# A change to a kernel

A Trainium2 kernel in Tile for eight cores. Each change is traced through the code before it is run; then its result is given, and at the end why.

## The inputs

From the reference program:

~~~python
D_MODEL = 1024
BATCH = 1
SEQ = 512
DEPTH = 1
HEAD_DIM = 64
MIX_WIDTH = D_MODEL
FOX_WIDTH = MIX_WIDTH // 2
SB_WIDTH = MIX_WIDTH - FOX_WIDTH
N_FOX_HEADS = FOX_WIDTH // HEAD_DIM
N_SB_HEADS = SB_WIDTH // HEAD_DIM
IN_PROJ_WIDTH = 3 * FOX_WIDTH + 3 * SB_WIDTH + N_FOX_HEADS
Q_BLOCK = 128
N_MEM = 256
N_XATTN_HEADS = 4
XATTN_HEAD_DIM = D_MODEL // N_XATTN_HEADS
N_GROUPS = 4
EXPERTS_PER_GROUP = 4
N_EXPERTS = N_GROUPS * EXPERTS_PER_GROUP
TOP_K_IN_GROUP = 2
D_FF_EXPERT = D_MODEL // 4
EPS = 1e-6
kernel_name = "hymba_fox_stickbreak_hmoe_layer"
_drawn_inputs = setup_float32
def setup_float32(seed: int = 0) -> dict:
    key = jax.random.key(0)
    ks = jax.random.split(key, 24)
    f32 = jnp.float32
    nrm = lambda k, shape, scale: jax.random.normal(k, shape, f32) * scale
    gain = lambda k, shape: 1.0 + 0.02 * jax.random.normal(k, shape, f32)
    L = DEPTH
    return {
        "x": jax.random.normal(ks[0], (BATCH, SEQ, D_MODEL), f32),
        "mem": jax.random.normal(ks[1], (BATCH, N_MEM, D_MODEL), f32),
        "norm_mix": gain(ks[2], (L, D_MODEL)),
        "w_in": nrm(ks[3], (L, D_MODEL, IN_PROJ_WIDTH), D_MODEL ** -0.5),
        "b_forget": 3.0 + 0.5 * jax.random.normal(ks[4], (L, N_FOX_HEADS), f32),
        "norm_fox_out": gain(ks[5], (L, FOX_WIDTH)),
        "norm_sb_out": gain(ks[6], (L, SB_WIDTH)),
        "w_out": nrm(ks[7], (L, MIX_WIDTH, D_MODEL), MIX_WIDTH ** -0.5),
        "norm_xattn": gain(ks[8], (L, D_MODEL)),
        "norm_mem": gain(ks[9], (L, D_MODEL)),
        "w_xq": nrm(ks[10], (L, D_MODEL, D_MODEL), D_MODEL ** -0.5),
        "w_xkv": nrm(ks[11], (L, D_MODEL, 2 * D_MODEL), D_MODEL ** -0.5),
        "w_xo": nrm(ks[12], (L, D_MODEL, D_MODEL), D_MODEL ** -0.5),
        "norm_ffn": gain(ks[13], (L, D_MODEL)),
        "w_router_group": nrm(ks[14], (L, D_MODEL, N_GROUPS), D_MODEL ** -0.5),
        "b_router_group": nrm(ks[15], (L, N_GROUPS), 0.01),
        "w_router_expert": nrm(ks[16], (L, D_MODEL, N_EXPERTS), D_MODEL ** -0.5),
        "b_router_expert": nrm(ks[17], (L, N_EXPERTS), 0.01),
        "w_exp_gate": nrm(ks[18], (L, N_EXPERTS, D_MODEL, D_FF_EXPERT), D_MODEL ** -0.5),
        "w_exp_up": nrm(ks[19], (L, N_EXPERTS, D_MODEL, D_FF_EXPERT), D_MODEL ** -0.5),
        "w_exp_down": nrm(ks[20], (L, N_EXPERTS, D_FF_EXPERT, D_MODEL), D_FF_EXPERT ** -0.5),
        "norm_final": gain(ks[21], (D_MODEL,)),
    }
def setup_float32(seed=0):
    import zlib
    import numpy as np
    out = dict(_drawn_inputs(seed))
    spreads = {}
    factors = {'norm_fox_out': 3.122,
     'norm_sb_out': 3.081,
     'norm_xattn': 8.0,
     'norm_mem': 8.0,
     'norm_ffn': 2.87,
     'b_router_group': 64.0,
     'b_router_expert': 6.866,
     'norm_final': 7.56}
    for name, (base, spread) in spreads.items():
        noise = np.random.default_rng([zlib.crc32(name.encode()), seed]).standard_normal(out[name].shape)
        drawn = base * np.exp(spread * noise) if base else spread * noise
        out[name] = __import__('jax').numpy.asarray(drawn.astype(out[name].dtype))
    for name, factor in factors.items():
        out[name] = (out[name] * factor).astype(out[name].dtype)
    return out
def setup_inputs():
    return {k: jnp.asarray(v).astype(jnp.bfloat16) for k, v in setup_float32(0).items()}
~~~

## The kernel

This version passes the check below. Parts that the changes do not touch are left out, as marked.

~~~python
import contextlib
import numpy as np
import ml_dtypes
import concourse.bass as bass
import concourse.tile as tile
from concourse import mybir
BF = mybir.dt.bfloat16
H16 = mybir.dt.float16
F32 = mybir.dt.float32
FR = mybir.dt.float32r
ACT = mybir.ActivationFunctionType
ALU = mybir.AluOpType
AX = mybir.AxisListType
GROUPS = [list(range(8))]
ALL8 = ("core_a", "core_b", "hbm")
PAIRS = ("core_b", "hbm", "core_a")
EPS = 1e-6
NEG = -1e30
def input_shard_spec():
    return {
        "mem": (None, ALL8, None),
        "b_forget": (None, ALL8),
        "w_xo": (None, ("core_a", "core_b"), None),
        "w_exp_gate": (None, PAIRS, None, None),
        "w_exp_up": (None, PAIRS, None, None),
        "w_exp_down": (None, PAIRS, None, None),
    }
def _tables():
    i = np.arange(128)
    r, c = i[:, None], i[None, :]
    ident = (r == c).astype(np.float32)
    mask_qk = np.where(c > r, NEG, 0.0)
    mask_kq = np.where(r > c, NEG, 0.0)
    mask_sb = np.where(r >= c, NEG, 0.0)
    ones = np.ones((128, 128))
    blk = (r // 64 == c // 64).astype(np.float32)
    tb = np.concatenate([mask_qk, mask_kq, mask_sb, ones, blk], axis=1)
    triu = np.where(r <= c, 1.0, 0.0)
    ntri = np.where(r >= c, -1.0, 0.0)
    tf = np.concatenate([triu, ntri, -ones, ones], axis=1)
    bf = ml_dtypes.bfloat16
    upto = (r <= c)[:64, :64].astype(np.float32)
    slot = np.ones((64, 1)) * (1 + np.arange(64))[None, :]
    ts = np.concatenate([upto, slot], axis=1)
    fold = (r // 2 == c // 2).astype(np.float32)
    return ident.astype(bf), ident.astype(np.float32), tb.astype(bf), tf.astype(np.float32), ts.astype(bf), fold
def kernel(tc, ins, outs):
    nc = tc.nc
    out = outs[0]
    V, S, T, P, Y = nc.vector, nc.scalar, nc.tensor, nc.gpsimd, nc.sync
    idb_d, idf_d, tb_d, tf_d, ts_d, fold_d = (nc.inline_tensor(a, name=n) for a, n in zip(
        _tables(), ("idb_const", "idf_const", "tb_const", "tf_const", "ts_const", "fold_const")))
    ET = mybir.EngineType
    es = contextlib.ExitStack()
    with es:
        cp_ = es.enter_context(tc.sbuf_pool(name="const", bufs=1))
        wp = es.enter_context(tc.sbuf_pool(name="work", bufs=1))
        ps = es.enter_context(tc.psum_pool(name="ps", bufs=8))
        def sb(shape, dt, name, tag=None):
            return wp.tile(shape, dt, name=name, tag=tag or name)
        def cb_(shape, dt, name):
            return cp_.tile(shape, dt, name=name)
        def bank(name, shape=None, dt=F32):
            return ps.tile(shape or [128, 512], dt, name=name, tag="bank")
        @contextlib.contextmanager
        def collective(shared_outs, sems):
            with tc.collective(replica_groups=GROUPS, shared_outs=shared_outs, sems=sems) as cc:
                def send(dst, src, sem, repeat=None, rearrange=None):
                    if repeat:
                        inc = cc.remote_dma_broadcast_einops(dst, src, remote_sem=cc.sems[sem], repeat=repeat)
                    else:
                        inc = cc.remote_dma_broadcast_einops(dst, src, remote_sem=cc.sems[sem], rearrange=rearrange)
                    return lambda: cc.wait_inc(cc.sems[sem], inc, acquire=[dst])
                yield cc, send
        def mm(o, l, r, start, stop=True):
            T.matmul(o, lhsT=l, rhs=r, start=start, stop=stop, skip_group_check=True)
        epst = cb_([128, 1], F32, "epst")
        V.memset(epst[:], EPS)
        def rstd(dst, src, n, name):
            t = sb(list(dst.shape), F32, f"rstd_{name}")
            S.activation(t[:], src, ACT.Ln, scale=1.0 / n, bias=epst[0:dst.shape[0], :])
            S.activation(dst, t[:], ACT.Exp, scale=-0.5)
        LNEXP = "natural_log_exp_and_others"
        es.enter_context(tc.manual_schedule(engines={ET.PE, ET.Activation, ET.DVE, ET.SP}))
        mraw = cb_([32, 1024], BF, "mraw")
        Y.dma_start(out=mraw[:], in_=ins["mem"][0])
        xraw = sb([128, 4, 1024], BF, "xraw")
        for i in range(4):
            Y.dma_start(out=xraw[:, i, :], in_=ins["x"][0, i * 128:(i + 1) * 128, :])
        idb = cb_([128, 128], BF, "idb")
        S.dma_start(out=idb[:], in_=idb_d[:, :])
        ident = idb[:]
        gst0 = cb_([16, 128], BF, "gst0")
        for i, n in enumerate(["norm_mix", "norm_mem"]):
            S.dma_start(out=gst0[i * 8:(i + 1) * 8, :], in_=ins[n][0].rearrange("(k p) -> k p", p=128))
        idf = cb_([128, 128], F32, "idf")
        P.dma_start(out=idf[:], in_=idf_d[:, :])
        identF = idf[:]
        identR = idf[:].bitcast(FR)
        S.preload_act_table_set(LNEXP)
        pid = Y.partition_id()
        w_in = ins["w_in"][0].rearrange("(k p) n -> p k n", p=128)
        wraw = sb([128, 8, 385], BF, "wraw")
        for j, base in enumerate((512, 2048, 0, 1536)):
            Y.dma_start(out=wraw[:, :, j * 64:(j + 1) * 64], in_=w_in[:, :, bass.ds(pid * 64 + base, 64)])
        Y.dma_start(out=wraw[:, :, 384:385], in_=w_in[:, :, bass.ds(pid + 3072, 1)], allow_slow_non_contiguous=True)
        tb = cb_([128, 640], BF, "tb")
        Y.dma_start(out=tb[:], in_=tb_d[:, :])
        mask_qk, mask_kq, mask_sb, ones, blk = (tb[:, i * 128:(i + 1) * 128] for i in range(5))
        for j, base in enumerate((1024, 2560)):
            Y.dma_start(out=wraw[:, :, 256 + j * 64:320 + j * 64], in_=w_in[:, :, bass.ds(pid * 64 + base, 64)])
        w_xkv = ins["w_xkv"][0].rearrange("(k p) n -> p k n", p=128)
        wkv = cb_([128, 8, 384], BF, "wkv")
        Y.dma_start(out=wkv[:, :, 0:128], in_=w_xkv[:, :, bass.ds(pid * 128, 128)])
        tf = cb_([128, 512], F32, "tf")
        Y.dma_start(out=tf[:], in_=tf_d[:, :])
        triu, onesR = tf[:, 0:128].bitcast(FR), tf[:, 384:512].bitcast(FR)
        ntri, nones = (tf[:, i * 128:(i + 1) * 128].bitcast(FR) for i in (1, 2))
        xown = cb_([64, 1024], BF, "xown")
        Y.dma_start(out=xown[:], in_=ins["x"][0, bass.ds(pid * 64, 64), :])
        Y.dma_start(out=wkv[:, :, 128:384], in_=w_xkv[:, :, bass.ds((pid // 2) * 256 + 1024, 256)])
        wxo = cb_([128, 2, 1024], BF, "wxo")
        Y.dma_start(out=wxo[:], in_=ins["w_xo"][0].rearrange("(k p) n -> p k n", p=128))
        wout = cb_([128, 8, 1024], BF, "wout")
        def load_wout():
            for h in range(2):
                Y.dma_start(out=wout[h * 64:h * 64 + 64, :, :], in_=ins["w_out"][0, h * 512:h * 512 + 512, :].rearrange("(k p) n -> p k n", p=64))
        gstage = cb_([32, 128], BF, "gstage")
        for i, n in enumerate(["norm_xattn", "norm_ffn"]):
            P.dma_start(out=gstage[i * 8:(i + 1) * 8, :], in_=ins[n][0].rearrange("(k p) -> k p", p=128))
        P.dma_start(out=gstage[16:24, :], in_=ins["norm_final"].rearrange("(k p) -> k p", p=128))
        P.dma_start(out=gstage[24:32, 0:64], in_=ins["norm_fox_out"][0].rearrange("(k p) -> k p", p=64))
        P.dma_start(out=gstage[24:32, 64:128], in_=ins["norm_sb_out"][0].rearrange("(k p) -> k p", p=64))
        bfr = cb_([128, 1], BF, "bfr")
        P.dma_start(out=bfr[:], in_=ins["b_forget"][:, :].to_broadcast([128, 1]))
        va = sb([128, 4, 128], F32, "va")
        vb = sb([128, 4, 128], F32, "vb")
        junk = sb([128, 1024], BF, "junk")
        junk2 = sb([128, 1024], BF, "junk2")
        msq = sb([32, 1024], BF, "msq")
        ssx = sb([128, 4], F32, "ssx")
        ssm = sb([32, 1], F32, "ssm")
        rsm = sb([32, 1], F32, "rsm")
        ms = sb([32, 1024], F32, "ms")
        qxz = sb([128, 8, 128], H16, "qxz")
        wz = cb_([128, 512], BF, "wz")
        V.memset(wz[:], 0.0)
        kk32 = sb([128, 512], F32, "kk")
        kb32 = sb([128, 512], F32, "kb")
        V.memset(kk32[64:128, :], 0.0)
        V.memset(kb32[0:64, :], 0.0)
        kk, kb_ = kk32[:].bitcast(FR), kb32[:].bitcast(FR)
        V.tensor_tensor_reduce(msq[:], mraw[:], mraw[:], 1.0, 0.0, ALU.mult, ALU.add, ssm[:])
        def keep_warm(n):
            warm = bank("warm")
            for _ in range(n):
                mm(warm[:], wz[:, 0:128], wz[:], True)
        keep_warm(9)
        g0p = bank("g0p", [128, 16], BF)
        T.transpose(g0p[:], gst0[:], ident[0:16, 0:16])
        g_mm = cb_([128, 16], F32, "g_mm")
        V.memset(va[:], 1.0)
        V.memset(vb[:], 0.0)
# ... lines 164 to 168 left out
        S.activation(junk[:], xraw[:, 3, :], ACT.Square, accum_out=ssx[:, 3:4])
        uT = sb([128, 8, 512], FR, "uT", "big16")
        tps = [bank(f"tp{b}", [128, 2, 512], BF) for b in range(4)]
        def x_transposes(i):
            for k in range(8):
                T.transpose(tps[k // 2][:, k % 2, i * 128:(i + 1) * 128], xraw[:, i, k * 128:(k + 1) * 128], ident)
# ... lines 175 to 178 left out
        keep_warm(3)
        V.tensor_tensor_reduce(junk2[:], xraw[:, 2, :], xraw[:, 2, :], 1.0, 0.0, ALU.mult, ALU.add, ssx[:, 2:3])
        V.tensor_scalar(ms[:], mraw[:], rsm[:], None, op0=ALU.mult)
        mtp = bank("mtp", [128, 8, 32])
        for k in range(8):
            T.transpose(mtp[:, k, :], ms[:, k * 128:(k + 1) * 128], identF[0:32, 0:32])
        rsx = sb([128, 4], F32, "rsx")
        rsxh = sb([128, 2, 4], BF, "rsxh")
        def evict(k):
            S.activation(uT[:, k, :], tps[k // 2][:, k % 2, :], ACT.Copy, scale=g_mix[:, k:k + 1])
            V.tensor_scalar(uT[:, 4 + k, :], tps[2 + k // 2][:, k % 2, :], g_mix[:, 4 + k:5 + k], None, op0=ALU.mult)
        evict(0)
        rstd(rsx[:], ssx[:], 1024, "x")
        evict(1)
        V.tensor_copy(rsxh[:, 0], rsx[:])
        V.tensor_tensor(rsxh[:, 1], rsx[:], rsxh[:, 0], op=ALU.subtract)
        evict(2)
        evict(3)
        m32 = sb([128, 8, 32], F32, "m32")
        V.tensor_tensor(m32[:], mtp[:], g_mem.unsqueeze(2).to_broadcast([128, 8, 32]), op=ALU.mult)
        wf = sb([128, 8, 385], FR, "wf", "w12")
        for j in range(4):
            P.tensor_copy(wf[:, :, j * 64:(j + 1) * 64], wraw[:, :, j * 64:(j + 1) * 64])
        P.tensor_copy(wf[:, :, 384:385], wraw[:, :, 384:385])
        P.tensor_copy(wf[:, :, 256:384], wraw[:, :, 256:384])
        P.memset(qxz[:], 0.0)
        mhl = sb([128, 8, 2, 32], H16, "mhl")
        P.tensor_copy(mhl[:, :, 0, :], m32[:])
        P.tensor_tensor(mhl[:, :, 1, :], m32[:], mhl[:, :, 0, :], op=ALU.subtract)
        mnT = sb([128, 8, 8, 2, 32], H16, "mnT", "t8a")
        mnTv = mnT[:].rearrange("p r k h t -> p r (k h t)")
        with collective([mnTv], 1) as (cc, send):
            send(mnTv, mhl[:].rearrange("p k h t -> p (k h t)"), 0, repeat="R p f -> S p R f")()
        half = P.partition_id() % 2
        mnh = sb([128, 8, 128], H16, "mnh")
        P.tensor_copy(mnh[:].rearrange("p k (r t) -> p k r t", r=4),
                      mnT[:, bass.ds(half * 4, 4), :, 0, :].rearrange("p r k t -> p k r t"))
        KO = (0, 4, 1, 5, 2, 6, 3, 7)
        def proj(p, c0, c1, n0=0, n1=8):
            for n_ in range(n0, n1):
                k = KO[n_]
                mm(p, wf[:, k, c0:c1], uT[:, k, :], n_ == 0, n_ == 7)
        qq = sb([128, 512], FR, "qq")
        vT = sb([128, 512], FR, "vT")
        fz = sb([128, 4], FR, "fz")
        fzx = sb([128, 4], FR, "fzx")
        V.memset(fzx[:].bitcast(F32), 0.0)
        pk, pq = bank("pk"), bank("pq")
        rsp = bank("rsp")
        proj(pk[:], 0, 128, 0, 4)
        for t in range(2):
            for i in range(4):
                mm(rsp[:, i * 128:(i + 1) * 128], rsxh[:, t, i:i + 1].to_broadcast([128, 128]), ident, t == 0 and i == 0)
        proj(pk[:], 0, 128, 4, 8)
        proj(pq[:], 128, 256)
        rsb = sb([128, 512], F32, "rsb")
        S.copy(rsb[:], rsp[:])
        S.preload_act_table(ACT.Softplus)
        V.scalar_tensor_tensor(kb_[64:128, :], pk[64:128, :], 0.125, rsb[64:128, :], ALU.mult, ALU.mult)
        V.scalar_tensor_tensor(kk[0:64, :], pk[0:64, :], 0.125, rsb[0:64, :], ALU.mult, ALU.mult)
        bneg = sb([128, 1], F32, "bneg")
        V.tensor_scalar(bneg[:], bfr[:], -1.0, None, op0=ALU.mult)
        V.tensor_tensor(qq[:], pq[:], rsb[:], op=ALU.mult)
        V.tensor_copy(wout[0:1, 0, 0:1], qq[0:1, 0:1])
        load_wout()
        pf_ = bank("pf_", [1, 512])
        proj(pf_[:], 384, 385)
        frow = sb([1, 512], F32, "frow")
        S.copy(frow[:], pf_[:])
        z0, z1, z2 = bank("z0"), bank("z1"), bank("z2")
        zt = [z0[:, 0:512], z1[:, 0:384], z2[:, 0:256], z1[:, 384:512]]
        spz = sb([128, 1280], FR, "spz")
        off = [0, 512, 896, 1152]
        spv = [spz[:, off[i]:off[i] + 512 - 128 * i] for i in range(4)]
        def z_mm(kb):
            mm(zt[kb], kb_[:, kb * 128:(kb + 1) * 128], qq[:, kb * 128:512], kb != 3)
            mm(zt[kb][:, 0:128], ident, mask_sb, False)
        z_mm(0)
        z_mm(1)
        z_mm(3)
        fps = bank("fps", [128, 4])
        for i in range(4):
            T.transpose(fps[:, i:i + 1], frow[:, i * 128:(i + 1) * 128], identF[0:1, 0:1])
        z_mm(2)
        V.tensor_tensor(fz[:], fps[:], rsx[:], op=ALU.mult)
        S.activation(fz[:], fz[:], ACT.Softplus, scale=-1.0, bias=bneg[:])
        S.activation(spv[0], zt[0], ACT.Softplus)
        for kb in (3, 1, 2):
            S.activation(spv[kb], zt[kb], ACT.Softplus)
        S.preload_act_table_set(LNEXP)
        s1a, s1b, s1c = bank("s1a"), bank("s1b"), bank("s1c")
        s1 = [s1b[:, 384:512], s1c[:, 0:256], s1b[:, 0:384], s1a[:, 0:512]]
        SO = (3, 1, 2, 0)
        for i in SO:
            n = (i + 1) * 128
            mm(s1[i], qq[:, i * 128:n], kk[:, 0:n], i != 0)
        for i in SO:
            mm(s1[i][:, i * 128:(i + 1) * 128], ident, mask_qk, False)
        Kf = sb([128, 8, 2, 256], H16, "Kf", "xraw")
        og = sb([128, 8, 64], F32, "og")
        VWf = sb([128, 8, 2, 512], H16, "VWf", "big16")
        Kfv = Kf[:].rearrange("p r h f -> p r (h f)")
        VWfv = VWf[:].rearrange("p r h f -> p r (h f)")
        col_b = collective([Kfv, og[:], VWfv], 3)
        cc, send = col_b.__enter__()
        mx = sb([128, 4], F32, "mx")
        nm = sb([128, 4], BF, "nm")
        pc = bank("pc", [128, 4])
        mm(pc[:], triu, fz[:], True)
        V.tensor_copy(fzx[:, 1:2], fz[:, 0:1])
        for i in (2, 3):
            V.tensor_tensor(fzx[:, i:i + 1], fzx[:, i - 1:i], fz[:, i - 1:i], op=ALU.add)
        mm(pc[:], onesR, fzx[:], False)
        cc_ = sb([128, 4], F32, "cc_")
        V.tensor_copy(cc_[:], pc[:])
        ccd = sb([128, 4, 128], FR, "ccd")
        for j in range(4):
            V.tensor_scalar(ccd[:, j], identF, cc_[:, j:j + 1], None, op0=ALU.mult)
        pv = bank("pv")
        proj(pv[:], 256, 384, 0, 4)
        for i in SO:
            mm(s1[i], onesR, ccd[:, 0:i + 1].rearrange("p j t -> p (j t)"), False)
        proj(pv[:], 256, 384, 4, 8)
        for i in SO:
            V.tensor_reduce(mx[:, i:i + 1], s1[i], axis=AX.X, op=ALU.max)
        V.tensor_scalar(nm[:], mx[:], -1.0, None, op0=ALU.mult)
        V.tensor_tensor(vT[:], pv[:], rsb[:], op=ALU.mult)
        wxq = sb([128, 8, 1024], BF, "wxq")
        def load_wxq(k0, k1):
            Y.dma_start(out=wxq[:, k0:k1], in_=ins["w_xq"][0, k0 * 128:k1 * 128].rearrange("(k p) n -> p k n", p=128))
        V.tensor_copy(wxq[0:1, 0, 0:1], vT[0:1, 0:1])
        for k0 in (0, 2):
            load_wxq(k0, k0 + 2)
        pz = sb([128, 1280], FR, "pz")
        pzv = [pz[:, off[i]:off[i] + 512 - 128 * i] for i in range(4)]
        for kbs in ((3, 1), (2,), (0,)):
            for kb in kbs:
                mm(zt[kb], ntri, spv[kb], False)
                for k2 in range(kb + 1, 4):
                    mm(zt[kb][:, (k2 - kb) * 128:], nones, spv[k2], False)
            for kb in kbs:
                S.activation(pzv[kb], zt[kb], ACT.Exp)
        pf = sb([128, 1280], FR, "pf")
        pfv = [pf[:, off[i]:off[i] + 512 - 128 * i] for i in range(4)]
        s2 = [bank("s2") for _ in range(4)]
        def fox_p(kb):
            n = 512 - 128 * kb
            mm(s2[kb][:, 0:n], kk[:, kb * 128:(kb + 1) * 128], qq[:, kb * 128:512], True)
            mm(s2[kb][:, 0:128], ident, mask_kq, False)
            for i in range(kb, 4):
                mm(s2[kb][:, (i - kb) * 128:(i - kb + 1) * 128], nm[:, i:i + 1].to_broadcast([128, 128]), ident, False)
            S.activation(pfv[kb], s2[kb][:, 0:n], ACT.Exp, bias=cc_[:, kb:kb + 1])
        fox_p(0)
        vtp = bank("vtp", [128, 4, 128])
        for i in range(4):
            mm(vtp[:, i, :], vT[:, i * 128:(i + 1) * 128], identR, i == 0)
        var = va[:].bitcast(FR)
        vbr = vb[:].bitcast(FR)
        V.tensor_copy(vb[:, :, 64:128], vtp[:, :, 64:128])
        V.tensor_copy(va[:, :, 0:64], vtp[:, :, 0:64])
        for kb in range(1, 4):
            fox_p(kb)
        oT = sb([128, 8, 64], F32, "oT")
        oTf = oT[:].rearrange("p a b -> p (a b)")
        po = bank("po")
        pob = bank("pob")
        for kb in range(4):
            mm(pob[:, kb * 128:512], vbr[:, kb, :], pzv[kb], kb == 0)
        V.tensor_copy(oTf[64:128, :], pob[64:128, :])
        for kb in range(4):
            mm(po[:, kb * 128:512], var[:, kb, :], pfv[kb], kb == 0)
        rden = sb([64, 512], F32, "rden")
        halves = (slice(0, 256), slice(256, 512))
        for cs in halves:
            S.activation(rden[:, cs], po[64:128, cs], ACT.Ln)
        for cs in halves:
            S.activation(rden[:, cs], rden[:, cs], ACT.Exp, scale=-1.0)
            V.tensor_tensor(oTf[0:64, cs], po[0:64, cs], rden[:, cs], op=ALU.mult)
        wait_o = send(og[:], oT[:], 1, rearrange="R p S t -> S p R t")
        V.tensor_copy(wxq[0:1, 4, 0:1], oTf[0:1, 511:512])
        for k0 in (4, 6):
            load_wxq(k0, k0 + 2)
        wait_o()
        hb = [bank("ha", [128, 4, 64]), bank("hb", [128, 4, 64])]
        def hc(c):
            return hb[c // 4][:, c % 4, :]
        for c in range(8):
            mm(hc(c), xown[:, c * 128:(c + 1) * 128], ident[0:64, 0:64], c % 4 == 0)
        gps = bank("gps", [128, 32], BF)
        G = cb_([128, 32], F32, "G")
        T.transpose(gps[:], gstage[:], ident[0:32, 0:32])
        V.tensor_copy(G[:], gps[:])
        g_xat, g_ffn, g_fin, g_o = (G[:, i * 8:(i + 1) * 8] for i in range(4))
        pvt = bank("pvt", [128, 2, 128])
        for d in range(2):
            for k in range(8):
                mm(pvt[:, d, :], wkv[:, k, 128 + d * 128:256 + d * 128], mnh[:, k, :], d == 0 and k == 0)
        vt = sb([128, 2, 128], H16, "vt")
        V.tensor_copy(vt[:], pvt[:])
        pkm = bank("pkm", [128, 256])
        n_mm = 0
        for k in range(8):
            for t in range(2):
                mm(pkm[:], wkv[:, k, 0:128], mnT[:, :, k, t, :], n_mm == 0)
                n_mm += 1
        khl = sb([128, 2, 256], H16, "khl")
        osq = sb([128, 8, 64], BF, "osq", "rsb")
        S.activation(osq[:, 0:4], og[:, 0:4], ACT.Square)
        V.tensor_tensor(osq[:, 4:8], og[:, 4:8], og[:, 4:8], op=ALU.mult)
        V.tensor_copy(khl[:, 0, :], pkm[:])
        V.tensor_tensor(khl[:, 1, :], pkm[:], khl[:, 0, :], op=ALU.subtract)
        wait_k = send(Kfv, khl[:].rearrange("p h f -> p (h f)"), 0, repeat="R p f -> S p R f")
        wait_k()
        t1 = sb([128, 8, 64], F32, "t1", "kk")
        P.tensor_tensor(t1[:], og[:], g_o.unsqueeze(2).to_broadcast([128, 8, 64]), op=ALU.mult)
        pso = bank("pso", [128, 64])
        for r in range(8):
            mm(pso[:], blk, osq[:, r, :], r == 0)
        rso = sb([128, 64], F32, "rso")
        rstd(rso[:], pso[:], 512, "o")
        vw = sb([128, 2, 512], H16, "vw")
        for j in range(2):
            pvw = bank("pvw")
            for d in range(2):
                mm(pvw[:], vt[:, d, :], wxo[:, d, j * 512:(j + 1) * 512], d == 0)
            S.copy(vw[:, j, :], pvw[:])
        wait_v = send(VWfv, vw[:].rearrange("p h f -> p (h f)"), 2, repeat="R p f -> S p R f")
        wait_v()
        col_b.__exit__(None, None, None)
        wr = cb_([128, 8, 20], BF, "wr")
        rb = cb_([64, 20], BF, "rb")
        wg = cb_([128, 2, 8, 256], BF, "wg")
        wu = cb_([128, 2, 8, 256], BF, "wu")
        wd = cb_([128, 2, 2, 1024], BF, "wd")
        rsob = rso[:].unsqueeze(1).to_broadcast([128, 8, 64])
        onh = sb([128, 8, 64], H16, "onh")
        onl = sb([128, 8, 64], H16, "onl")
        on32 = sb([128, 8, 64], F32, "on32", "qq")
        for kh in (slice(0, 4), slice(4, 8)):
            V.tensor_tensor(onh[:, kh], t1[:, kh], rsob[:, kh], op=ALU.mult)
        P.tensor_tensor(on32[:], t1[:], rsob, op=ALU.mult)
        V.tensor_tensor(onl[:], on32[:], onh[:], op=ALU.subtract)
        V.tensor_copy(wr[0:1, 0, 0:1], onh[0:1, 0, 0:1])
        Y.dma_start(out=wr[:, :, 0:4], in_=ins["w_router_group"][0].rearrange("(k p) n -> p k n", p=128), allow_slow_non_contiguous=True)
        Y.dma_start(out=wr[:, :, 4:20], in_=ins["w_router_expert"][0].rearrange("(k p) n -> p k n", p=128), allow_slow_non_contiguous=True)
        Y.dma_start(out=rb[:, 0:4], in_=ins["b_router_group"][:, :].to_broadcast([64, 4]))
        Y.dma_start(out=rb[:, 4:20], in_=ins["b_router_expert"][:, :].to_broadcast([64, 16]))
        ts = cb_([64, 128], BF, "ts")
        upto, slotno = ts[:, 0:64], ts[:, 64:128]
        Y.dma_start(out=ts[:], in_=ts_d[:, :])
        fold = sb([128, 128], F32, "fold", "junk2")
        Y.dma_start(out=fold[:], in_=fold_d[:, :])
        gfb_ = sb([128, 512], BF, "gfb", "junk")
        for dh in range(2):
            Y.dma_start(out=gfb_[dh::2, :],
                        in_=ins["norm_final"][dh * 512:(dh + 1) * 512].unsqueeze(0).to_broadcast([64, 512]))
        def load_gu(e):
            Y.dma_start(out=wg[:, e], in_=ins["w_exp_gate"][0, e].rearrange("(k p) n -> p k n", p=128))
            Y.dma_start(out=wu[:, e], in_=ins["w_exp_up"][0, e].rearrange("(k p) n -> p k n", p=128))
        load_gu(0)
        def out_mm(a, k0, k1):
            for c in range(8):
                for k in range(k0, k1):
                    mm(hc(c), wout[:, k, c * 128:(c + 1) * 128], a[:, k, :], False)
        out_mm(onh, 0, 4)
        out_mm(onh, 4, 8)
        out_mm(onl, 0, 8)
        hx32 = sb([128, 8, 64], F32, "hx32", "vT")
        hxh = sb([128, 8, 64], H16, "hxh")
        hxl = sb([128, 8, 64], H16, "hxl")
        sq2 = sb([128, 8, 64], BF, "sq2")
        for b in range(2):
            sl = slice(4 * b, 4 * b + 4)
            gxb = g_xat[:, sl].unsqueeze(2).to_broadcast([128, 4, 64])
            V.tensor_tensor(hxh[:, sl, :], hb[b][:], gxb, op=ALU.mult)
            V.tensor_tensor(hx32[:, sl, :], hb[b][:], gxb, op=ALU.mult)
            S.activation(sq2[:, sl, :], hb[b][:], ACT.Square)
            V.tensor_tensor(hxl[:, sl, :], hx32[:, sl, :], hxh[:, sl, :], op=ALU.subtract)
        pxq = [bank("pxqa", [128, 4, 64]), bank("pxqb", [128, 4, 64])]
        def xq(half, a, k0, k1, first=False):
            for c in range(4):
                for k in range(k0, k1):
                    cc = 4 * half + c
                    mm(pxq[half][:, c, :], wxq[:, k, cc * 128:(cc + 1) * 128], a[:, k, :], first and c == 0 and k == 0)
        xq(0, hxh, 0, 4, True)
        xq(1, hxh, 0, 4, True)
        xq(0, hxh, 4, 8)
        pss2 = bank("pss2", [128, 64])
        for c in range(8):
            mm(pss2[:], ones, sq2[:, c, :], c == 0, c == 7)
        xq(0, hxl, 0, 8)
        xq(1, hxh, 4, 8)
# ... lines 471 to 477 left out
        qx32 = sb([128, 8, 64], F32, "qx32", "qx32")
        qxl = sb([128, 8, 64], H16, "qxl")
        rs3b = rsx3[:].unsqueeze(1).to_broadcast([128, 4, 64])
        pl = bank("pl", [128, 2, 256])
        plt = [bank("plt0", [128, 2, 2, 64]), bank("plt1", [128, 2, 2, 64])]
        started = [False, False]
        for hf in range(2):
            sl = slice(4 * hf, 4 * hf + 4)
            qz = qxz[:, sl, hf * 64:hf * 64 + 64]
            V.tensor_tensor(qz, pxq[hf][:], rs3b, op=ALU.mult)
            V.tensor_tensor(qx32[:, sl, :], pxq[hf][:], rs3b, op=ALU.mult)
            V.tensor_tensor(qxl[:, sl, :], qx32[:, sl, :], qz, op=ALU.subtract)
            for par in range(2):
                for d in range(2):
                    c = 2 * (2 * hf + par) + d
                    mm(pl[:, par, :], qxz[:, c, :], Kf[:, c, 0, :], hf == 0 and par == 0 and d == 0)
        for hf in range(2):
            for kt, lo in ((0, 0), (1, 0), (0, 1)):
                for par in range(2):
                    for j in range(2):
                        for d in range(2):
                            c = 2 * (2 * hf + par) + d
                            q_ = qxl[:, c, :] if lo else qxz[:, c, hf * 64:hf * 64 + 64]
                            mm(plt[par][:, j, hf, :], Kf[:, c, kt, j * 128:(j + 1) * 128], q_, not started[par])
                            started[par] = True
        xmx = sb([128, 2], F32, "xmx")
        V.tensor_reduce(xmx[:], pl[:], axis=AX.X, op=ALU.max)
        xnm = sb([128, 2], BF, "xnm")
        V.tensor_scalar(xnm[:], xmx[:], -1.0, None, op0=ALU.mult)
        wrf = sb([128, 8, 20], F32, "wrf")
        V.tensor_copy(wrf[:], wr[:])
        pxt = sb([128, 2, 2, 128], H16, "pxt")
        pxn = sb([128, 2, 2, 128], H16, "pxn")
        rxd = sb([128, 2, 128], F32, "rxd")
        for par in range(2):
            for j in range(2):
                mm(plt[par][:, j].rearrange("p a b -> p (a b)"), xnm[:, par:par + 1].to_broadcast([128, 128]), ident, False)
            S.activation(pxt[:, par], plt[par][:].rearrange("p j a b -> p j (a b)"), ACT.Exp)
        pxd = [bank("pxd0", [128, 128]), bank("pxd1", [128, 128])]
        for par in range(2):
            for j in range(2):
                mm(pxd[par][:], ones, pxt[:, par, j, :], j == 0, j == 1)
            S.activation(rxd[:, par], pxd[par][:], ACT.Ln)
            S.activation(rxd[:, par], rxd[:, par], ACT.Exp, scale=-1.0)
            V.tensor_tensor(pxn[:, par], pxt[:, par], rxd[:, par].unsqueeze(1).to_broadcast([128, 2, 128]), op=ALU.mult)
        keep_warm(2)
        def vw_mm(par, half):
            for c in range(4 * half, 4 * half + 4):
                for hf in range(2):
                    for j in range(2):
                        mm(hc(c), VWf[:, 2 * (2 * hf + par) + j, half, (c % 4) * 128:(c % 4) * 128 + 128],
                           pxn[:, par, j, hf * 64:hf * 64 + 64], False)
        vw_mm(0, 0)
        vw_mm(0, 1)
        vw_mm(1, 0)
        vw_mm(1, 1)
        CAP = 32
        ug = sb([128, 2, 8, 4, CAP], BF, "ug", "w12")
        gtall = sb([128, 8, 2 * CAP], BF, "gtall", "pf")
        yrecv = sb([128, 4, 8, 2, CAP], BF, "yrecv", "t8a")
        big = sb([128, 2, 2048], BF, "big", "big16")
        usend = big[:, 0].rearrange("p (h m g k s) -> p h m g k s", h=2, m=2, g=4, k=4)
# ... lines 540 to 542 left out
        gtall2 = second[:, 2048:2048 + 8 * (2 * CAP)].rearrange("p (r f) -> p r f", r=8)
        yrecv2 = sb([128, 4, 8, 2, CAP], BF, "yrecv2", "wraw")
        gsend = sb([128, 2, 4, 2 * CAP], BF, "gsend")
        sgall = sb([128, 4, 8 * CAP], BF, "sgall", "spz")
        hidall = sb([128, 4, 8, CAP], BF, "hidall", "pz")
        ysm = sb([128, 8, 128], BF, "ysm", "t1")
        ofg = sb([128, 8, 512], BF, "ofg", "wxq")
        rsg = sb([128, 8], F32, "rsg")
        flg = sb([128, 8], F32, "flg")
        col_c = collective([t.rearrange(d) for t, d in (
            (ug[:], "p h r k t -> p (h r k t)"), (gtall[:], "p r f -> p (r f)"), (yrecv[:], "p q r c t -> p (q r c t)"),
            (yrecv2[:], "p q r c t -> p (q r c t)"), (ofg[:], "p r d -> p (r d)"))] + [second[:], rsg[:], flg[:]], 11)
        CC, send = col_c.__enter__()
        def batch(sem):
            incs, dsts = [], []
            def send_(dst, src, _, rearrange=None, repeat=None):
                kw = dict(rearrange=rearrange) if rearrange else dict(repeat=repeat)
                incs.append(CC.remote_dma_broadcast_einops(dst, src, remote_sem=CC.sems[sem], **kw))
                dsts.append(dst)
                return lambda: None
            return send_, lambda: CC.wait_inc(CC.sems[sem], sum(incs), acquire=dsts)
# ... lines 564 to 566 left out
        for b in range(2):
            sl = slice(4 * b, 4 * b + 4)
            V.tensor_tensor(h3g[:, sl, :], hb[b][:], g_ffn[:, sl].unsqueeze(2).to_broadcast([128, 4, 64]), op=ALU.mult)
            S.activation(sq3[:, sl, :], hb[b][:], ACT.Square)
        prt = bank("prt", [64, 32])
        for b in range(2):
            for k in range(4 * b, 4 * b + 4):
                mm(prt[:, 0:20], h3g[:, k, :], wrf[:, k, :], k == 0)
            for c in range(4 * b, 4 * b + 4):
                mm(prt[:, 20:21], sq3[:, c, :], ones[:, 0:1], False)
        ptok = [bank("ptok0", [64, 512]), bank("ptok1", [64, 512])]
        for k in range(8):
            T.transpose(ptok[k // 4][:, (k % 4) * 128:(k % 4) * 128 + 128], h3g[:, k, :], identF)
        for b in range(2):
            S.copy(h3[:, :, :, b], hb[b][:])
# ... lines 582 to 600 left out
        def residual(c):
            mm(hq[c], h3[:, c].rearrange("p a b -> p (a b)"), identF, c % 2 == 0)
# ... lines 603 to 605 left out
        def select(t, src):
            V.tensor_tensor(sel[:, t], slotno[:, t * CAP:(t + 1) * CAP].unsqueeze(1).to_broadcast([64, 4, CAP]),
                            src.unsqueeze(2).to_broadcast([64, 4, CAP]), op=ALU.is_equal)
            return sel[:, t].rearrange("p g s -> p (g s)")
# ... lines 610 to 625 left out
        V.tensor_scalar(n1[:], t8[:, 0:1], -1.0, None, op0=ALU.mult)
        def gather(sl, ug, send, mid=None):
            for h in range(2):
                for m in range(2):
                    gu = bank("gu", [128, 4, 4, CAP])
                    for k in range(4):
                        mm(gu[:, k].rearrange("p g s -> p (g s)"), utok[:, (4 * h + k) * 128:(4 * h + k) * 128 + 128], sl, k == 0)
                    (V.tensor_copy if m else S.copy)(usend[:, h, m].rearrange("p g k s -> p k g s"), gu[:])
                if mid and h == 0:
                    mid()
                send(ug[:, h].rearrange("p r k t -> p r (k t)"), usend[:, h].rearrange("p m g k s -> p (m g) (k s)"), h,
                     rearrange="R p S f -> S p R f")()
        fl = sb([1, 1], F32, "fl")
        fli = sb([1, 1], mybir.dt.int32, "fli")
        def longest_list():
            V.tensor_reduce(fl[:], flg[0:1, :], axis=AX.X, op=ALU.max)
            V.tensor_copy(fli[:], fl[:])
# ... lines 643 to 656 left out
        def gate_weights():
# ... lines 658 to 669 left out
            return gib
        def gates(gib, sl, gtall, send):
            pg_ = bank("pg_", [128, 2, 2, 4, CAP])
            for x in range(4):
                mm(pg_[:, x // 2, x % 2].rearrange("p g s -> p (g s)"), gib[:, x:x + 1].to_broadcast([64, 128]), sl, x == 0)
            for m in range(2):
                V.tensor_copy(gsend[:, m, :, 0:2 * CAP].rearrange("p g (e s) -> p e g s", e=2), pg_[:, m])
            send(gtall, gsend[:].rearrange("p m g f -> p (m g) f"), 2, rearrange="R p S f -> S p R f")()
        def sel_spread(t):
            sx = sb([64, 2, 4, 2, CAP], BF, "selx")
            V.memset(sx[:], 0.0)
            for a in range(2):
                V.tensor_copy(sx[:, a, :, a], sel[:, t])
            return sx
        def sel_tokens(sx, name):
            pst = bank("pst", [128, 2, 2, 64], BF)
            for a in range(2):
                for gp in range(2):
                    T.transpose(pst[:, gp, a], sx[:, a, 2 * gp:2 * gp + 2].rearrange("p g a s -> p (g a s)"), ident[0:64, 0:64])
            st = sb([128, 2, 128], BF, name)
            V.tensor_copy(st[:].rearrange("p g (t a) -> p g a t", a=2), pst[:])
            return st
        def ffn_mm(p, w, e, f, h, ug=ug):
            for k in range(4):
                mm(p[:], w[:, e, 4 * h + k, f * 128:(f + 1) * 128], ug[:, h, :, k, :], h == 0 and k == 0, h == 1 and k == 3)
        def silu(e, f, pg):
            sg = sgall[:, 2 * e + f, :].rearrange("p (r s) -> p r s", r=8)
            S.activation(sg, pg[:], ACT.Silu)
        def gated(e, f, pu, gtall=gtall):
            i = 2 * e + f
            sg = sgall[:, i, :].rearrange("p (r s) -> p r s", r=8)
            V.tensor_tensor(sg, sg, gtall[:, :, e * CAP:(e + 1) * CAP], op=ALU.mult)
            V.tensor_tensor(hidall[:, i], pu[:], sg, op=ALU.mult)
        def ffn(e, f, ug=ug, gtall=gtall):
            pg, pu = bank("pg", [128, 8, CAP]), bank("pu", [128, 8, CAP])
            for p, w in ((pg, wg), (pu, wu)):
                for h in range(2):
                    ffn_mm(p, w, e, f, h, ug)
                if w is wg:
                    silu(e, f, pg)
            gated(e, f, pu, gtall)
        def down(q0, n, yr, send):
            pys = [[bank("py", [128, 8, CAP]) for _ in range(2)] for _ in range(n)]
            for i0, i1 in ((0, 3), (3, 4)):
# ... lines 714 to 724 left out
        def slots(q, yr):
            yp = bank("yp", [128, 2, 128])
            for gp in range(2):
                for m in range(2):
                    r = 4 * m + 2 * gp
                    mm(yp[:, gp], yr[:, q, r:r + 2].rearrange("p r c t -> p (r c t)"), ident, gp == 0 and m == 0)
            (S.copy if q in (1, 2) else V.tensor_copy)(ysm[:, 2 * q:2 * q + 2], yp[:])
        def scatter(q, st):
            for a in range(2):
                mm(hq[q], st[:, a], ysm[:, 2 * q + a], False)
# ... lines 735 to 780 left out
        def square(b, h, qs):
            cb = slice(qs[0] * 128, qs[-1] * 128 + 128)
            S.activation(sqf[:, cb], h, ACT.Square, accum_out=ssf[:, b:b + 1])
        def final(h, qs):
            cb = slice(qs[0] * 128, qs[-1] * 128 + 128)
            V.tensor_tensor(ofu[:, cb], h, gfb_[:, cb], op=ALU.mult)
            for q in qs:
                incs.append(CC.remote_dma_broadcast_einops(ofv[q], ofu[:, q * 128:(q + 1) * 128], remote_sem=CC.sems[7], repeat="R p f -> S p R f"))
# ... lines 789 to 818 left out
~~~

## The check

Each version is built for the chip and then run in the instruction-level simulator with its race detector on. The run must end, and the outputs must be finite and agree with the reference within bounds. A version can fail by a data race, a semaphore race, a deadlock, NaN or inf, wrong values, a read of memory that it has not written, or a refusal by the build. The simulator fills memory that was never written with NaN and refuses most reads of bytes that still belong to an earlier tile. Tile gives a tile its slot at its first write; tiles of one tag take their slots in the order in which the code first writes them, while other ready work may be reordered; a deadlock over slots is found when the kernel is built. The race detector takes semaphore waits and drains, with what follows from them, as order. Queue order serves between TensorE's matmuls and transposes, except in the row-tile case below; on another engine it does not order a compute instruction's write after an earlier compute instruction's read, whatever the distance. It also counts as data races, when nothing orders them, two engines on one PSUM bank and 32-partition quadrant, reads included; two matmuls from different row tiles of one tiling mode into one bank and quadrant; and two Pool instructions in which different Q7 cores both read or both write the same 16 partitions, the cores being counted from each operand's start partition. A wait on an engine's compute instruction covers its earlier compute instructions. Most reads of SBUF or PSUM bytes last written under another tensor's name are refused, padding included.

## Change 1, to the kernel above

~~~diff
--- before.py
+++ after.py
@@ -37,7 +37,8 @@
     tb = np.concatenate([mask_qk, mask_kq, mask_sb, ones, blk], axis=1)
     triu = np.where(r <= c, 1.0, 0.0)
     ntri = np.where(r >= c, -1.0, 0.0)
-    tf = np.concatenate([triu, ntri, -ones, ones], axis=1)
+    shift = np.where(c == r + 64, 1.0, 0.0)
+    tf = np.concatenate([triu, ntri, -ones, ones, shift], axis=1)
     bf = ml_dtypes.bfloat16
     upto = (r <= c)[:64, :64].astype(np.float32)
     slot = np.ones((64, 1)) * (1 + np.arange(64))[None, :]
@@ -99,11 +100,13 @@
         identR = idf[:].bitcast(FR)
         S.preload_act_table_set(LNEXP)
         pid = Y.partition_id()
+        pidV = V.partition_id()
         w_in = ins["w_in"][0].rearrange("(k p) n -> p k n", p=128)
-        wraw = sb([128, 8, 385], BF, "wraw")
+        wraw = sb([128, 8, 384], BF, "wraw")
+        wfr = sb([128, 8, 8], BF, "wfr")
         for j, base in enumerate((512, 2048, 0, 1536)):
             Y.dma_start(out=wraw[:, :, j * 64:(j + 1) * 64], in_=w_in[:, :, bass.ds(pid * 64 + base, 64)])
-        Y.dma_start(out=wraw[:, :, 384:385], in_=w_in[:, :, bass.ds(pid + 3072, 1)], allow_slow_non_contiguous=True)
+        Y.dma_start(out=wfr[:], in_=w_in[:, :, 3072:3080], allow_slow_non_contiguous=True)
         tb = cb_([128, 640], BF, "tb")
         Y.dma_start(out=tb[:], in_=tb_d[:, :])
         mask_qk, mask_kq, mask_sb, ones, blk = (tb[:, i * 128:(i + 1) * 128] for i in range(5))
@@ -112,15 +115,16 @@
         w_xkv = ins["w_xkv"][0].rearrange("(k p) n -> p k n", p=128)
         wkv = cb_([128, 8, 384], BF, "wkv")
         Y.dma_start(out=wkv[:, :, 0:128], in_=w_xkv[:, :, bass.ds(pid * 128, 128)])
-        tf = cb_([128, 512], F32, "tf")
+        tf = cb_([128, 640], F32, "tf")
         Y.dma_start(out=tf[:], in_=tf_d[:, :])
         triu, onesR = tf[:, 0:128].bitcast(FR), tf[:, 384:512].bitcast(FR)
         ntri, nones = (tf[:, i * 128:(i + 1) * 128].bitcast(FR) for i in (1, 2))
         xown = cb_([64, 1024], BF, "xown")
-        Y.dma_start(out=xown[:], in_=ins["x"][0, bass.ds(pid * 64, 64), :])
-        Y.dma_start(out=wkv[:, :, 128:384], in_=w_xkv[:, :, bass.ds((pid // 2) * 256 + 1024, 256)])
         wxo = cb_([128, 2, 1024], BF, "wxo")
-        Y.dma_start(out=wxo[:], in_=ins["w_xo"][0].rearrange("(k p) n -> p k n", p=128))
+        def load_late():
+            Y.dma_start(out=xown[:], in_=ins["x"][0, bass.ds(pid * 64, 64), :])
+            Y.dma_start(out=wkv[:, :, 128:384], in_=w_xkv[:, :, bass.ds((pid // 2) * 256 + 1024, 256)])
+            Y.dma_start(out=wxo[:], in_=ins["w_xo"][0].rearrange("(k p) n -> p k n", p=128))
         wout = cb_([128, 8, 1024], BF, "wout")
         def load_wout():
             for h in range(2):
@@ -194,25 +198,19 @@
         V.tensor_tensor(rsxh[:, 1], rsx[:], rsxh[:, 0], op=ALU.subtract)
         evict(2)
         evict(3)
+        uTo = sb([128, 8, 64], FR, "uTo")
+        V.tensor_copy(uTo[:], uT[:, :, bass.ds(pidV * 64, 64)])
         m32 = sb([128, 8, 32], F32, "m32")
         V.tensor_tensor(m32[:], mtp[:], g_mem.unsqueeze(2).to_broadcast([128, 8, 32]), op=ALU.mult)
-        wf = sb([128, 8, 385], FR, "wf", "w12")
+        wf = sb([128, 8, 384], FR, "wf", "w12")
+        wff = sb([128, 8, 8], FR, "wff")
         for j in range(4):
             P.tensor_copy(wf[:, :, j * 64:(j + 1) * 64], wraw[:, :, j * 64:(j + 1) * 64])
-        P.tensor_copy(wf[:, :, 384:385], wraw[:, :, 384:385])
-        P.tensor_copy(wf[:, :, 256:384], wraw[:, :, 256:384])
-        P.memset(qxz[:], 0.0)
+        P.tensor_copy(wff[:], wfr[:])
         mhl = sb([128, 8, 2, 32], H16, "mhl")
         P.tensor_copy(mhl[:, :, 0, :], m32[:])
-        P.tensor_tensor(mhl[:, :, 1, :], m32[:], mhl[:, :, 0, :], op=ALU.subtract)
         mnT = sb([128, 8, 8, 2, 32], H16, "mnT", "t8a")
         mnTv = mnT[:].rearrange("p r k h t -> p r (k h t)")
-        with collective([mnTv], 1) as (cc, send):
-            send(mnTv, mhl[:].rearrange("p k h t -> p (k h t)"), 0, repeat="R p f -> S p R f")()
-        half = P.partition_id() % 2
-        mnh = sb([128, 8, 128], H16, "mnh")
-        P.tensor_copy(mnh[:].rearrange("p k (r t) -> p k r t", r=4),
-                      mnT[:, bass.ds(half * 4, 4), :, 0, :].rearrange("p r k t -> p k r t"))
         KO = (0, 4, 1, 5, 2, 6, 3, 7)
         def proj(p, c0, c1, n0=0, n1=8):
             for n_ in range(n0, n1):
@@ -230,6 +228,24 @@
             for i in range(4):
                 mm(rsp[:, i * 128:(i + 1) * 128], rsxh[:, t, i:i + 1].to_broadcast([128, 128]), ident, t == 0 and i == 0)
         proj(pk[:], 0, 128, 4, 8)
+        pfo = bank("pfo", [64, 8])
+        for k in KO:
+            mm(pfo[:], uTo[:, k, :], wff[:, k, :], k == 0)
+        fsend = sb([64, 8], F32, "fsend")
+        V.tensor_copy(fsend[:], pfo[:])
+        frecv = sb([64, 8], F32, "frecv")
+        with collective([mnTv, frecv[:]], 2) as (cc, send):
+            wait_f = send(frecv[:].unsqueeze(2), fsend[:].unsqueeze(2), 1, rearrange="R p S f -> S p R f")
+            P.tensor_tensor(mhl[:, :, 1, :], m32[:], mhl[:, :, 0, :], op=ALU.subtract)
+            wait_m = send(mnTv, mhl[:].rearrange("p k h t -> p (k h t)"), 0, repeat="R p f -> S p R f")
+            wait_f()
+            wait_m()
+        P.tensor_copy(wf[:, :, 256:384], wraw[:, :, 256:384])
+        P.memset(qxz[:], 0.0)
+        half = P.partition_id() % 2
+        mnh = sb([128, 8, 128], H16, "mnh")
+        P.tensor_copy(mnh[:].rearrange("p k (r t) -> p k r t", r=4),
+                      mnT[:, bass.ds(half * 4, 4), :, 0, :].rearrange("p r k t -> p k r t"))
         proj(pq[:], 128, 256)
         rsb = sb([128, 512], F32, "rsb")
         S.copy(rsb[:], rsp[:])
@@ -238,13 +254,21 @@
         V.scalar_tensor_tensor(kk[0:64, :], pk[0:64, :], 0.125, rsb[0:64, :], ALU.mult, ALU.mult)
         bneg = sb([128, 1], F32, "bneg")
         V.tensor_scalar(bneg[:], bfr[:], -1.0, None, op0=ALU.mult)
+        V.tensor_copy(xown[0:1, 0:1], kk[0:1, 0:1].bitcast(F32))
+        load_late()
+        fps = bank("fps", [128, 4])
+        mm(fps[:], identF[0:64, :], frecv[:, 0:8:2], True)
+        mm(fps[:], tf[0:64, 512:640], frecv[:, 1:8:2], False)
         V.tensor_tensor(qq[:], pq[:], rsb[:], op=ALU.mult)
         V.tensor_copy(wout[0:1, 0, 0:1], qq[0:1, 0:1])
         load_wout()
-        pf_ = bank("pf_", [1, 512])
-        proj(pf_[:], 384, 385)
-        frow = sb([1, 512], F32, "frow")
-        S.copy(frow[:], pf_[:])
+        V.tensor_tensor(fz[:], fps[:], rsx[:], op=ALU.mult)
+        S.activation(fz[:], fz[:], ACT.Softplus, scale=-1.0, bias=bneg[:])
+        V.tensor_copy(fzx[:, 1:2], fz[:, 0:1])
+        for i in (2, 3):
+            V.tensor_tensor(fzx[:, i:i + 1], fzx[:, i - 1:i], fz[:, i - 1:i], op=ALU.add)
+        pv = bank("pv")
+        proj(pv[:], 256, 384, 0, 4)
         z0, z1, z2 = bank("z0"), bank("z1"), bank("z2")
         zt = [z0[:, 0:512], z1[:, 0:384], z2[:, 0:256], z1[:, 384:512]]
         spz = sb([128, 1280], FR, "spz")
@@ -253,15 +277,12 @@
         def z_mm(kb):
             mm(zt[kb], kb_[:, kb * 128:(kb + 1) * 128], qq[:, kb * 128:512], kb != 3)
             mm(zt[kb][:, 0:128], ident, mask_sb, False)
-        z_mm(0)
-        z_mm(1)
-        z_mm(3)
-        fps = bank("fps", [128, 4])
-        for i in range(4):
-            T.transpose(fps[:, i:i + 1], frow[:, i * 128:(i + 1) * 128], identF[0:1, 0:1])
+        for kb in (0, 1, 3):
+            z_mm(kb)
+        pc = bank("pc", [128, 4])
+        mm(pc[:], triu, fz[:], True)
+        mm(pc[:], onesR, fzx[:], False)
         z_mm(2)
-        V.tensor_tensor(fz[:], fps[:], rsx[:], op=ALU.mult)
-        S.activation(fz[:], fz[:], ACT.Softplus, scale=-1.0, bias=bneg[:])
         S.activation(spv[0], zt[0], ACT.Softplus)
         for kb in (3, 1, 2):
             S.activation(spv[kb], zt[kb], ACT.Softplus)
@@ -283,19 +304,11 @@
         cc, send = col_b.__enter__()
         mx = sb([128, 4], F32, "mx")
         nm = sb([128, 4], BF, "nm")
-        pc = bank("pc", [128, 4])
-        mm(pc[:], triu, fz[:], True)
-        V.tensor_copy(fzx[:, 1:2], fz[:, 0:1])
-        for i in (2, 3):
-            V.tensor_tensor(fzx[:, i:i + 1], fzx[:, i - 1:i], fz[:, i - 1:i], op=ALU.add)
-        mm(pc[:], onesR, fzx[:], False)
         cc_ = sb([128, 4], F32, "cc_")
         V.tensor_copy(cc_[:], pc[:])
         ccd = sb([128, 4, 128], FR, "ccd")
         for j in range(4):
             V.tensor_scalar(ccd[:, j], identF, cc_[:, j:j + 1], None, op0=ALU.mult)
-        pv = bank("pv")
-        proj(pv[:], 256, 384, 0, 4)
         for i in SO:
             mm(s1[i], onesR, ccd[:, 0:i + 1].rearrange("p j t -> p (j t)"), False)
         proj(pv[:], 256, 384, 4, 8)
@@ -307,8 +320,7 @@
         def load_wxq(k0, k1):
             Y.dma_start(out=wxq[:, k0:k1], in_=ins["w_xq"][0, k0 * 128:k1 * 128].rearrange("(k p) n -> p k n", p=128))
         V.tensor_copy(wxq[0:1, 0, 0:1], vT[0:1, 0:1])
-        for k0 in (0, 2):
-            load_wxq(k0, k0 + 2)
+        load_wxq(0, 2)
         pz = sb([128, 1280], FR, "pz")
         pzv = [pz[:, off[i]:off[i] + 512 - 128 * i] for i in range(4)]
         for kbs in ((3, 1), (2,), (0,)):
@@ -355,8 +367,8 @@
             S.activation(rden[:, cs], rden[:, cs], ACT.Exp, scale=-1.0)
             V.tensor_tensor(oTf[0:64, cs], po[0:64, cs], rden[:, cs], op=ALU.mult)
         wait_o = send(og[:], oT[:], 1, rearrange="R p S t -> S p R t")
-        V.tensor_copy(wxq[0:1, 4, 0:1], oTf[0:1, 511:512])
-        for k0 in (4, 6):
+        V.tensor_copy(wxq[0:1, 2, 0:1], oTf[0:1, 511:512])
+        for k0 in (2, 4, 6):
             load_wxq(k0, k0 + 2)
         wait_o()
         hb = [bank("ha", [128, 4, 64]), bank("hb", [128, 4, 64])]
~~~

### Trace

1. Hunks in order.
- `_tables`: `tf` grows to [128,640] with `shift` (1 where c == r+64).
- Loads: `pidV` is new, `wraw` shrinks to 384 columns, `wfr` [128,8,8] takes columns 3072:3080, the `tf` tile widens, and the `xown`, `wkv[128:384]` and `wxo` loads move into `load_late`.
- `uTo` [128,8,64] FR is cut from `uT`. `wf` shrinks, `wff` is new, and the first collective, `mnh`, the V-column cast and the `qxz` memset leave this place.
- New bank `pfo`, tiles `fsend` and `frecv`, and a collective of 2 sems; then the moved Pool work.
- `load_late` behind a write of `xown[0:1,0:1]`; `fps` by two matmuls; the `pf_` projection and `frow` go; `fz`, `fzx` and the first half of `pv` come earlier.
- `pc` moves between z_mm(3) and z_mm(2). The old `pc`, `fzx` and `pv` places go.
- `wxq`: one load early, three later.

2. Tables. `tf` is built from five 128-wide blocks, so it is 640 wide, and the tile is 640. `triu` 0:128, `ntri` 128:256, `nones` 256:384 and `onesR` 384:512 keep their places. The shift is at 512:640, as read. Widths agree.

3. Input columns. IN_PROJ_WIDTH = 3·512 + 3·512 + 8 = 3080, so 3072:3080 is the eight forget columns and stays in bounds. Each run is 16 bytes, and the load carries `allow_slow_non_contiguous=True`. Is anything still using column 384 of `wraw` or `wf`? `proj(pf_[:], 384, 385)` and its cast are both deleted. Printed users stop at 384.

4. `uTo`: `V.tensor_copy(uTo[:], uT[:, :, bass.ds(pidV * 64, 64)])`. On core 0 it reads tokens 0:64, on core 3 192:256, on core 7 448:512; the bound 512 holds. Writers of `uT` are `evict(0..3)`: ScalarE writes k = 0..3, VectorE 4..7. The copy follows evict(3) in the code, and Tile tracks the read over a dynamic slice, so ScalarE's part gets a wait and VectorE's own writes too. The register belongs to VectorE, the engine that uses it. Source and destination are FR in SBUF, so the operand is legal. Whether `partition_id()` exists on VectorE rests on the builder; SP and Pool both use it in the printed code.

5. `pfo`: `mm(pfo[:], uTo[:, k, :], wff[:, k, :], k == 0)` over KO = 0,4,1,5,2,6,3,7. lhsT is [128,64], rhs [128,8], out [64,8]; k=0 is first and the only start. `wff` is written by Pool from `wfr`, all eight columns, before. Row p, column h is token pid·64+p, head h, with g_mix applied and without the token's rstd. Both operands were written as FR tiles.

6. The exchange. Source view `fsend[:].unsqueeze(2)` is [64,8,1] as p S f, destination [64,8,1] as p R f. So core S gets `frecv[p, r]` = head S for token 64r+p. All 64×8 entries are written by the eight senders, with no hole for NaN. Semaphores: `mnT` uses index 0, `frecv` index 1, two are declared, and each wait takes its own `inc` on its own sem. Can one wait be met by the other's increments? No, the indices differ. The view differs from `frecv[:]` in shared_outs, but the `col_c` list likewise names views of tiles. Four-byte runs are slow; the Trainium skill calls small descriptors a cost, not an error.

7. Does Pool hang? Pool: wf casts j=0..3, `wff`, mhl high, send f (needs `fsend`, which needs `pfo`), mhl low, send m, both waits, then `wf[256:384]`. PE: pk, rsp, pk, pfo, pq, fps (needs wait_f), pv half (needs wf[256:384]). Neither pk nor pfo needs anything behind the waits. `fsend` on VectorE precedes every VectorE instruction that needs fps. `pq` uses columns 128:256, cast before the collective. Peers run the same order, so there is no cycle. The later reuse of `uT`'s slot by `VWf` waits for the pv second half, which depends on the cast ahead of `col_b`: no loop there either.

8. `fps`: first matmul lhsT `identF[0:64, :]` [64,128], rhs `frecv[:, 0:8:2]` [64,4]. Row m<64, column i gets frecv[m,2i] = token 128i+m; rows 64..127 get zero, and the start covers all four quadrants. The second, with the shift, puts frecv[r,2i+1] = token 128i+64+r into row 64+r and adds zero above. i=0: tokens 0..127; i=3: frecv columns 6 and 7, tokens 384..511. That is the layout of the old transposes and of `rsx` (token 128i+p). Both operands are F32 at partition 0, the same row tile, so PE order holds. `fz = fps*rsx` supplies the missing rstd once.

9. `fz` chain: VectorE product, ScalarE softplus with `bneg` (written before), VectorE `fzx[:,1]`=fz0, `fzx[:,2]`=fz0+fz1, `fzx[:,3]`=that+fz2. Column 0 was zeroed by the memset. `pc` then takes triu·fz with start, then onesR·fzx without start, nothing else in that bank. Softplus is preloaded before, and LNEXP after the z softplus, so the table order still serves.

10. Banks, eight slots in first-write order: pk, rsp, pfo, pq, fps, pv, z0, z1, pc, z2, s1a, s1c, s1b. When s1b asks: pv, z0, z1, pc, z2, s1a, s1c live, seven; s1b is the eighth. Were the five earlier ones freed by instructions in front? pk by kb_/kk, rsp by `S.copy(rsb)`, pfo by fsend, pq by qq, fps by fz: all earlier in program order, none behind s1. At the head tp0..3, mtp, pk, rsp, pfo is eight, and the evictions do not depend on pfo's slot. Next comes s2[0]: its release needs z or pc, s1 or pv, whose readers (cc_, mx, vT, pz) stand before fox_p(0); then s2[0], vtp, three s2, pob and po make seven. s1b is also released by the `mx` reduces. The count is tight yet closes.

11. z group: z_mm(3) writes z1[384:512] without start, after z_mm(1) started that bank; its bits are clear, so it overwrites. `pc` between does not touch z1. The split `pv` is alone in its bank.

12. Late loads. `V.tensor_copy(xown[0:1, 0:1], kk[0:1, 0:1].bitcast(F32))` comes after kk[0:64] is written, and the DMA overwrites that byte pair with a tracked wait. `xown`, `wkv[128:384]` and `wxo` are first read after wait_o (hc, pvt, pvw). The SP queue waits for kk, which needs no later SP load.

13. `wxq`: early rows 0:2; the marker now writes row 2, and loads 2, 4, 6 cover 2:8, so all eight rows are written before xq.

14. Pool work moved: `qxz` is zeroed after the collective, with its writers much later on VectorE under tracked dependencies; `mnh` reads `mnT` after wait_m.

15. Space: out go frow 2048, wraw 16, wf 32; in come uTo 2048, wff 256, wfr 128, tf 512, fsend and frecv 64. The net is about 0.9 KiB per partition. The total cannot be formed because parts are left out; growth is small. Tags `wraw` (yrecv2 4096 of 6144 bytes) and `w12` still hold their second tenants.

16. Weighing. No step gives a failure. The riskiest new access is PE's read of `frecv`, closed by `wait_f()` with `acquire=[dst]`; next comes the eight-bank moment at s1b, closed by the early frees of step 10. What remains open is the builder's view of a VectorE `partition_id` and of the 64-partition, one-element send, plus unseen space. The forecast is that the version passes.

Verdict before the run: it passes the check (chance of passing: 77 in 100).

### Result

The version passed the check.

## Why change 1 passed

A near version read memory that it had not written, or went out of bounds:

~~~text
concourse.bass_interp.WorkerFailure: Worker process crashed during simulation: 1 (exit code 1)
Worker 1 raised RuntimeError: Attempt to read data for sbuf tensor fsend_272 (id: 47) accessed memory that's uninitialized
~~~

From that version to this one (the hunks that bear on the fault; 3 others are left out):

~~~diff
--- before.py
+++ after.py
@@ -212,18 +212,4 @@
         mnT = sb([128, 8, 8, 2, 32], H16, "mnT", "t8a")
         mnTv = mnT[:].rearrange("p r k h t -> p r (k h t)")
-        fsend = sb([64, 8], F32, "fsend")
-        frecv = sb([64, 8], F32, "frecv")
-        with collective([mnTv, frecv[:]], 2) as (cc, send):
-            wait_f = send(frecv[:].unsqueeze(2), fsend[:].unsqueeze(2), 1, rearrange="R p S f -> S p R f")
-            P.tensor_tensor(mhl[:, :, 1, :], m32[:], mhl[:, :, 0, :], op=ALU.subtract)
-            wait_m = send(mnTv, mhl[:].rearrange("p k h t -> p (k h t)"), 0, repeat="R p f -> S p R f")
-            wait_f()
-            wait_m()
-        P.tensor_copy(wf[:, :, 256:384], wraw[:, :, 256:384])
-        P.memset(qxz[:], 0.0)
-        half = P.partition_id() % 2
-        mnh = sb([128, 8, 128], H16, "mnh")
-        P.tensor_copy(mnh[:].rearrange("p k (r t) -> p k r t", r=4),
-                      mnT[:, bass.ds(half * 4, 4), :, 0, :].rearrange("p r k t -> p k r t"))
         KO = (0, 4, 1, 5, 2, 6, 3, 7)
         def proj(p, c0, c1, n0=0, n1=8):
@@ -246,5 +232,19 @@
         for k in KO:
             mm(pfo[:], uTo[:, k, :], wff[:, k, :], k == 0)
+        fsend = sb([64, 8], F32, "fsend")
         V.tensor_copy(fsend[:], pfo[:])
+        frecv = sb([64, 8], F32, "frecv")
+        with collective([mnTv, frecv[:]], 2) as (cc, send):
+            wait_f = send(frecv[:].unsqueeze(2), fsend[:].unsqueeze(2), 1, rearrange="R p S f -> S p R f")
+            P.tensor_tensor(mhl[:, :, 1, :], m32[:], mhl[:, :, 0, :], op=ALU.subtract)
+            wait_m = send(mnTv, mhl[:].rearrange("p k h t -> p (k h t)"), 0, repeat="R p f -> S p R f")
+            wait_f()
+            wait_m()
+        P.tensor_copy(wf[:, :, 256:384], wraw[:, :, 256:384])
+        P.memset(qxz[:], 0.0)
+        half = P.partition_id() % 2
+        mnh = sb([128, 8, 128], H16, "mnh")
+        P.tensor_copy(mnh[:].rearrange("p k (r t) -> p k r t", r=4),
+                      mnT[:, bass.ds(half * 4, 4), :, 0, :].rearrange("p r k t -> p k r t"))
         proj(pq[:], 128, 256)
         rsb = sb([128, 512], F32, "rsb")
~~~

The easiest place to break is the send of `fsend`. Tile takes dependencies from the history of accesses as the code traces them, so a read waits only for writes traced before it. Here `V.tensor_copy(fsend[:], pfo[:])` stands ahead of `wait_f = send(frecv[:].unsqueeze(2), fsend[:].unsqueeze(2), ...)`. The send therefore depends on that copy, on `pfo`, and through it on `uTo` and `wff`.

The near version opened the collective right after `mnTv`, before `pfo` had been computed, and left the copy in its later place. At the send `fsend` had no writer, so nothing made the send wait. The copy could only become a write after a read. The message names exactly this: "Attempt to read data for sbuf tensor fsend_272 ... accessed memory that's uninitialized". Moving the whole collective behind the copy cures it.

On the receiving side `wait_f()` executes nothing by default. It makes later accesses to `frecv`, the two `fps` matmuls, wait for the announced count. Eight senders fill columns 0 to 7, so every one of the 64×8 entries is written. The two matmuls then place token 128i+p in row p, the layout that `rsx` has.

On a chip. No chip run of this version is shown, and a pass in the simulator leaves that open.

The trace in hindsight. The forecast was right. Step 7's "send f (needs `fsend`, which needs `pfo`)" touches the deciding order, but no step asks whether the write is traced before the send, and step 16 ranks `frecv` as riskiest instead. Step 7 is false in listing "both waits" as Pool work between send m and the cast of `wf[256:384]`: `wait_inc` by default executes nothing and holds no engine. Its finding of no cycle stands. The space figures recount to 912 bytes net, and the eight-bank counts hold. The pass settles the doubts on a VectorE `partition_id`, the 64-partition send and unseen space.

To carry over. When a collective is added or moved in a Tile kernel, check that each send's source is written earlier in the code than the send, because a write traced later cannot order it.
